# A change to a kernel

A Trainium2 kernel in Tile. Each change is traced through the code before it is run; then its result is given, and at the end why.

## The reference

~~~python
import math
import jax, jax.numpy as jnp
from jax import lax
import numpy as np
D_MODEL = 2048
BATCH = 1
SEQ = 256
DEPTH = 1
N_HEADS = 16
QK_NOPE_DIM = 128
ROPE_DIM = 64
V_HEAD_DIM = 128
Q_LORA_RANK = 512
KV_LORA_RANK = 512
MLA_WIDTH = N_HEADS * V_HEAD_DIM
CONV_WIDTH = D_MODEL
CONV_K = 3
ROPE_THETA = 10000.0
RMS_EPS = 1e-6
BLOCK_Q = 128
IN_SPLIT = [
    Q_LORA_RANK,
    KV_LORA_RANK,
    ROPE_DIM,
    MLA_WIDTH,
    CONV_WIDTH,
    CONV_WIDTH,
    CONV_WIDTH,
    CONV_WIDTH,
    D_MODEL,
    D_MODEL,
]
IN_TOTAL = sum(IN_SPLIT)
kernel_name = "hybrid_mla_shortconv_gated_merge"
def _rmsnorm(x, g):
    xf = x.astype(jnp.float32)
    r = lax.rsqrt(jnp.mean(xf * xf, axis=-1, keepdims=True) + RMS_EPS)
    return (xf * r * g.astype(jnp.float32)).astype(x.dtype)
def _rope_tables(positions):
    inv_freq = ROPE_THETA ** (-jnp.arange(0, ROPE_DIM, 2, dtype=jnp.float32) / ROPE_DIM)
    ang = positions.astype(jnp.float32)[..., None] * inv_freq
    return jnp.cos(ang), jnp.sin(ang)
def _apply_rope(x, cos, sin):
    xf = x.astype(jnp.float32)
    x1, x2 = jnp.split(xf, 2, axis=-1)
    out = jnp.concatenate([x1 * cos - x2 * sin, x1 * sin + x2 * cos], axis=-1)
    return out.astype(x.dtype)
def _causal_mla_attention(q_nope, q_rope, k_nope, k_rope, v):
    b, s, h, _ = q_nope.shape
    nb = s // BLOCK_Q
    scale = 1.0 / math.sqrt(QK_NOPE_DIM + ROPE_DIM)
    qn_blocks = q_nope.reshape(b, nb, BLOCK_Q, h, QK_NOPE_DIM).transpose(1, 0, 2, 3, 4)
    qr_blocks = q_rope.reshape(b, nb, BLOCK_Q, h, ROPE_DIM).transpose(1, 0, 2, 3, 4)
    key_pos = jnp.arange(s, dtype=jnp.int32)
    def one_block(args):
        qn, qr, blk = args
        sc = (jnp.einsum('bqhd,bkhd->bhqk', qn, k_nope)
              + jnp.einsum('bqhr,bkr->bhqk', qr, k_rope)).astype(jnp.float32) * scale
        q_pos = blk * BLOCK_Q + jnp.arange(BLOCK_Q, dtype=jnp.int32)
        mask = key_pos[None, :] <= q_pos[:, None]
        sc = jnp.where(mask[None, None], sc, -jnp.inf)
        p = jax.nn.softmax(sc, axis=-1).astype(v.dtype)
        return jnp.einsum('bhqk,bkhd->bqhd', p, v)
    out = lax.map(one_block, (qn_blocks, qr_blocks, jnp.arange(nb, dtype=jnp.int32)))
    return out.transpose(1, 0, 2, 3, 4).reshape(b, s, h, V_HEAD_DIM)
def setup_inputs(seed: int = 0) -> dict:
    key = jax.random.key(seed)
    ks = jax.random.split(key, 16)
    f32 = jnp.float32
    def w(k, shape, fan_in):
        return jax.random.normal(k, shape, f32) * (fan_in ** -0.5)
    def gain(k, n):
        return 1.0 + 0.02 * jax.random.normal(k, (n,), f32)
    x = jax.random.normal(ks[0], (BATCH, SEQ, D_MODEL), f32)
    start = jax.random.randint(ks[1], (BATCH, 1), 0, 1024, dtype=jnp.int32)
    positions = start + jnp.arange(SEQ, dtype=jnp.int32)[None, :]
    return {
        "x": x,
        "positions": positions,
        "pre_norm_g": gain(ks[2], D_MODEL),
        "w_in": w(ks[3], (D_MODEL, IN_TOTAL), D_MODEL),
        "q_a_norm_g": gain(ks[4], Q_LORA_RANK),
        "w_q_b": w(ks[5], (Q_LORA_RANK, N_HEADS * (QK_NOPE_DIM + ROPE_DIM)), Q_LORA_RANK),
        "kv_a_norm_g": gain(ks[6], KV_LORA_RANK),
        "w_kv_b": w(ks[7], (KV_LORA_RANK, N_HEADS * (QK_NOPE_DIM + V_HEAD_DIM)), KV_LORA_RANK),
        "conv_w": w(ks[8], (CONV_K, CONV_WIDTH), CONV_K),
        "w_o_mla": w(ks[9], (MLA_WIDTH, D_MODEL), MLA_WIDTH),
        "w_o_conv": w(ks[10], (CONV_WIDTH, D_MODEL), CONV_WIDTH),
        "w_out": w(ks[11], (D_MODEL, D_MODEL), D_MODEL),
        "post_norm_g": gain(ks[12], D_MODEL),
    }
def reference(x, positions, pre_norm_g, w_in, q_a_norm_g, w_q_b, kv_a_norm_g, w_kv_b,
              conv_w, w_o_mla, w_o_conv, w_out, post_norm_g):
    b, s, _ = x.shape
    cos, sin = _rope_tables(positions)
    for _layer in range(DEPTH):
        h = _rmsnorm(x, pre_norm_g)
        proj = jnp.einsum('bsd,de->bse', h, w_in)
        cuts = [int(c) for c in np.cumsum(IN_SPLIT)[:-1]]
        (q_a, c_kv, k_rope, z_mla, c_in, b_gate, c_gate, z_conv,
         g_mla, g_conv) = jnp.split(proj, cuts, axis=-1)
        q = jnp.einsum('bsr,re->bse', _rmsnorm(q_a, q_a_norm_g), w_q_b)
        q = q.reshape(b, s, N_HEADS, QK_NOPE_DIM + ROPE_DIM)
        q_nope, q_rope = q[..., :QK_NOPE_DIM], q[..., QK_NOPE_DIM:]
        kv = jnp.einsum('bsr,re->bse', _rmsnorm(c_kv, kv_a_norm_g), w_kv_b)
        kv = kv.reshape(b, s, N_HEADS, QK_NOPE_DIM + V_HEAD_DIM)
        k_nope, v = kv[..., :QK_NOPE_DIM], kv[..., QK_NOPE_DIM:]
        q_rope = _apply_rope(q_rope, cos[:, :, None, :], sin[:, :, None, :])
        k_rope = _apply_rope(k_rope, cos, sin)
        attn = _causal_mla_attention(q_nope, q_rope, k_nope, k_rope, v)
        attn = attn.reshape(b, s, MLA_WIDTH) * jax.nn.silu(z_mla)
        y_mla = jnp.einsum('bse,ed->bsd', attn, w_o_mla)
        u = c_gate * c_in
        u_pad = jnp.pad(u, ((0, 0), (CONV_K - 1, 0), (0, 0)))
        conv = sum(conv_w[k] * u_pad[:, k:k + s] for k in range(CONV_K))
        y_conv = jnp.einsum('bse,ed->bsd', b_gate * conv * jax.nn.silu(z_conv), w_o_conv)
        merged = jax.nn.sigmoid(g_mla) * y_mla + jax.nn.sigmoid(g_conv) * y_conv
        out = jnp.einsum('bsd,de->bse', merged, w_out)
        x = x + _rmsnorm(out, post_norm_g)
    return x
_drawn_inputs = setup_inputs
def setup_inputs(seed=0):
    import zlib
    import numpy as np
    out = dict(_drawn_inputs(seed))
    spreads = {}
    factors = {'q_a_norm_g': 8.0, 'kv_a_norm_g': 8.0, 'post_norm_g': 4.103}
    for name, (base, spread) in spreads.items():
        noise = np.random.default_rng([zlib.crc32(name.encode()), seed]).standard_normal(out[name].shape)
        drawn = base * np.exp(spread * noise) if base else spread * noise
        out[name] = __import__('jax').numpy.asarray(drawn.astype(out[name].dtype))
    for name, factor in factors.items():
        out[name] = (out[name] * factor).astype(out[name].dtype)
    return out
~~~

## The kernel

This version passes the check below. Parts that the changes do not touch are left out, as marked.

~~~python
import math
from contextlib import ExitStack
import numpy as np
import concourse.bass as bass
import concourse.tile as tile
from concourse import mybir
from concourse._compat import with_exitstack
from concourse.masks import make_causal_mask, make_identity
F32 = mybir.dt.float32
F32R = mybir.dt.float32r
I32 = mybir.dt.int32
AF = mybir.ActivationFunctionType
ALU = mybir.AluOpType
PSUM = bass.MemoryType.PSUM
P = 128
S = 256
NT = S // P
D = 2048
KD = D // P
H = 16
# ... lines 21 to 23 left out
R = 512
KR = R // P
HG = 2
NG = H // HG
HV = 4
NV = H // HV
# ... lines 30 to 32 left out
UNIT = 2048
LINE = 32
HALF = UNIT // 2
SQ = S // 4
XW = S + R
PV = {}
# ... lines 39 to 49 left out
def _parts_exact(bits, n):
# ... lines 51 to 53 left out
    for _ in range(n):
# ... lines 55 to 57 left out
        out.append(float(c))
# ... lines 59 to 65 left out
def tile_layer(ctx: ExitStack, tc: tile.TileContext, xw, w0, xb, x, pos, pvec, post_g, wc, wz, wcv, wkr, wqk, wqr, wv, cwr, wsq, xf, out):
# ... lines 67 to 77 left out
    wpool = ctx.enter_context(tc.tile_pool(name="wpool", bufs=1))
    psum = ctx.enter_context(tc.tile_pool(name="psum", bufs=1, space=PSUM))
    dram = ctx.enter_context(tc.tile_pool(name="dram", bufs=1, space=bass.MemoryType.DRAM))
    plan = []
    def add(ap, width=UNIT):
        plan.append((ap, width))
        return len(plan) - 1
    u_qa = [add(xw[i - 3] if i > 2 else None, 2 * XW) for i in range(KD // 2)]
    u_ckv = [add(wc[k]) for k in range(4)]
    u_kr = add(wkr, HALF)
    u_gate, u_head, u_grp = [[0] * 4 for _ in range(NV)], [[0] * 4 for _ in range(H)], {}
    made = {h: [] for h in range(H)}
    for h in range(H):
        g, second = divmod(h, HG)
        if g + 1 < NG:
            made[h].append(("a" if second else "r", g + 1))
    first = [("a", 0), ("r", 0), ("v", 0)]
    order = []
    for h in range(H):
# ... lines 97 to 99 left out
            order += [("z", 4 * (h // HV) + 3)]
        order += (first if h == 0 else []) + [(h, 0), (h, 1), (h, 2)] + made[h] + [(h, 3)]
    for i, j in order:
        if i == "z":
            u_gate[j // 4][j % 4] = add(wz[j // 4, j % 4])
        elif i in ("a", "r", "v"):
# ... lines 106 to 111 stand in the diff
            u_d[c][n][k] = add(wsq[n, c, k])
    out_order = [(0, 0), (0, 1), (1, 0), (1, 1), (0, 2), (1, 2), (0, 3), (1, 3)]
# ... lines 114 to 120 stand in the diff
        if t is None:
            t = wpool.tile([P, UNIT], F32, name=f"raw{i}", tag="raw", bufs=3)
        if i == 0:
            pieces = [(S, XW, w0), (XW, 2 * XW, xb[0])]
        elif i in (1, 2):
            pieces = [(j * XW, (j + 1) * XW, xb[2 * i - 1 + j]) for j in range(2)]
        else:
# ... lines 128 to 134 stand in the diff
            tc.keep_in_program_order(nc.sync.dma_start(out=tables_pi, in_=pos))
        if i == u_ckv[1]:
            tc.keep_in_program_order(nc.sync.dma_start(out=x_tok, in_=x))
    def split_unit(i):
        t, w = raws.pop(i), plan[i][1]
        parts = []
        if i == u_kr:
            t = t[:, :w].rearrange("p (k c) -> p k c", k=KD)
            for h in range(2):
                both = wpool.tile([P, HALF], F32R, name=f"whi{i}_{h}", tag="whi", bufs=5)
                both = both[:, :].rearrange("p (k j c) -> p k j c", k=KD // 2, j=2)
                ks = slice(h * KD // 2, (h + 1) * KD // 2)
                split_act(both[:, :, 0], both[:, :, 1], t[:, ks])
                parts.append(both.rearrange("p k j c -> p k (j c)"))
            splits[i] = parts
            return
        if i <= u_qa[-1]:
            hi, lo = (wpool.tile([P, HALF], F32R, name=f"{o}{i}", tag=o, bufs=5) for o in ("whi", "wlo"))
            for j in range(2):
                k, o = 2 * i + j, j * XW
                src = x_first if k == 0 else t[:, o : o + S]
                split_scaled(x_both, src, k)
                split_act(hi[:, j * R : (j + 1) * R], lo[:, j * R : (j + 1) * R], t[:, o + S : o + XW], True)
            splits[i] = [(hi, lo)]
            return
        for h in range(0, w, HALF):
            n = min(HALF, w - h)
            if u_out[3, 0] <= i < u_out[3, 3]:
                both = spool.tile([P, 2, HALF], F32R, name=f"whl{i}_{h}", tag=LAST[len(last_parts)], bufs=1)
                last_parts.append(both)
                hi, lo = both[:, 0, :], both[:, 1, :]
            else:
                hi = wpool.tile([P, HALF], F32R, name=f"whi{i}_{h}", tag="whi", bufs=5)
                lo = wpool.tile([P, HALF], F32R, name=f"wlo{i}_{h}", tag="wlo", bufs=5)
            split_act(hi[:, :n], lo[:, :n], t[:, h : h + n], i == u_head[0][1], i in (u_grp["r", 0], u_grp["v", 0], u_head[0][0]))
            parts.append((hi, lo))
        splits[i] = parts
    def ahead(i, raw=3, split=1):
        while done["raw"] < min(i + raw, done["end"]):
            load_raw(done["raw"])
            done["raw"] += 1
        while done["split"] < min(i + 1 + split, done["end"]):
            while done["raw"] <= done["split"]:
                load_raw(done["raw"])
                done["raw"] += 1
            split_unit(done["split"])
            done["split"] += 1
    def take(i):
        ahead(i)
        return pieces(splits.pop(i))
    def pieces(parts):
        def piece(j, n):
            o = j * n
            h, o = o // HALF, o % HALF
            return parts[h][0][:, o : o + n], parts[h][1][:, o : o + n]
        return piece
    def bank(name, tag="mm", bufs=4):
        return psum.tile([P, 512], F32, name=name, tag=tag, bufs=bufs)
    def product(ps, a, b, first, last, **kw):
        (ah, al), (bh, bl) = a, b
        matmul(ps, ah, bh, start=first, stop=False, **kw)
        matmul(ps, ah, bl, start=False, stop=False, **kw)
        matmul(ps, al, bh, start=False, stop=last, **kw)
    def first_parts(blocks):
        for ps, w, both, first, _ in blocks:
            matmul(ps[:, :], w[0], both, start=first, stop=False)
    def second_parts(blocks):
        for ps, w, both, _, last in blocks:
            matmul(ps[:, :S], w[1], both[:, :S], start=False, stop=last)
    def split_act(hi, lo, src, keep=False, later=False):
        a = nc.scalar.activation(hi, src, AF.Copy)
        b = nc.vector.tensor_tensor(lo, src, hi.bitcast(F32), op=ALU.subtract)
# ... lines 207 to 213 left out
    def col(name, k=0):
        o, _ = PV[name]
# ... lines 216 to 225 left out
    for _ in range(8):
# ... lines 227 to 236 left out
    def both_tile(n, i):
        return hp.tile([P, 4, 2 * S], F32R, name=f"{n}_both{i}", tag=f"both{i}", bufs=1)
    class Both:
        def __init__(self, n):
            self.tiles = [both_tile(n, i) for i in range(4)]
# ... lines 242 to 273 left out
    def turned(src, via, n, far=None, queue=nc.gpsimd):
# ... lines 275 to 277 left out
        if far is None:
            far = dram.tile([P, P * n], F32, name="far", tag=f"far{n}", bufs=4)[:, :]
# ... lines 280 to 304 left out
        for t, (src, junk) in enumerate(chunks):
# ... lines 306 to 313 left out
    def input_norm():
# ... lines 315 to 319 left out
        rt = temp("r_turned", (P, LINE), bufs=1)
        temp("pad_n", (P, S - LINE), bufs=1)
        nc.vector.transpose(rt[:, :], r_both[:, :])
        far = dram.tile([NT, S // NT], F32, name="far_r")
# ... lines 324 to 337 left out
    for n, shape, bufs in (("qn_hi", (P, HG, S), 1), ("qn_lo", (P, HG, S), 1), ("kn", (P, 2, HG, S), 1), ("qr", (P, HG, S), 2)):
# ... lines 339 to 377 left out
        for dst, src in ((cos_t, n1), (sin_t, n2)):
# ... lines 379 to 388 left out
    def rope(src, dst, keep=False):
        a, b = temp("rp_a", bufs=1), temp("rp_b", bufs=1)
        first = nc.vector.tensor_tensor(a[:, :], src, cos_t[:, :], op=ALU.mult)
# ... lines 392 to 400 left out
        for i, ws, first, last in ((0, wh, True, False), (2, wh, False, False), (0, wl_, False, True)):
# ... lines 402 to 405 left out
    def latent_norm(name, pss, then=None):
# ... lines 407 to 415 left out
        far = dram.tile([P, NT * R], F32, name=f"far_{name}")
        for t in range(NT):
            nc.scalar.activation(f[:, t, :], pss[t][:, :], AF.Copy, scale=r[:, t : t + 1])
            go, _ = turned(f[:, t, :], temp("cw", (P, 512), bufs=2), 4, far[:, t * R : (t + 1) * R], nc.sync)
# ... lines 420 to 423 left out
    def latent_split(name, both, g):
        f = lat_f[name].rearrange("p t (i k x) -> p k t i x", i=4, k=KR)
        for k in range(KR):
            hi, lo = (both[:, k, o : o + S].rearrange("p (t i x) -> p t i x", t=NT, i=4) for o in (0, S))
# ... lines 428 to 434 left out
        ahead(u_qa[i], raw=3 + len(early), split=0)
# ... lines 436 to 467 left out
    def pair(name, shape, bufs=1):
# ... lines 469 to 522 left out
    def make(i, j, *more):
# ... lines 524 to 528 left out
    def scores(h):
# ... lines 530 to 533 left out
        mm = matmul
# ... lines 535 to 543 left out
    def softmax(h, sc, wide_sc, behind):
# ... lines 545 to 548 left out
        for dst, src in ((half, sc[:, P:S]), (wide_half, wide_sc[:, S:])):
            now = nc.scalar.activation(dst[:, :], src, AF.Copy)
            if behind:
                tc.keep_in_program_order(now)
        nc.vector.tensor_tensor(p[:, :P], sc[:, :P], half[:, :], op=ALU.add)
        nc.vector.tensor_tensor(p[:, :P], p[:, :P], mask[:, :P], op=ALU.add)
        nc.vector.tensor_tensor(p[:, P:], wide_sc[:, :S], wide_half[:, :], op=ALU.add)
        nc.vector.tensor_tensor(p[:, P:], p[:, P:], mask[:, P:], op=ALU.add)
        mx, sm, rs = temp("mx", (P, NT)), temp("sm", (P, NT)), temp("rs", (P, NT))
        nb = temp("nb", (P, NT))
        for t in range(NT):
            o = slice(t * P, (2 * t + 1) * P)
            nc.vector.reduce_max(mx[:, t : t + 1], p[:, o], axis=mybir.AxisListType.X)
        nc.vector.tensor_scalar(nb[:, :], mx[:, :], -SCALE, None, op0=ALU.mult)
        for t in range(NT):
            o = slice(t * P, (2 * t + 1) * P)
            nc.scalar.activation(
                p[:, o], p[:, o], AF.Exp, bias=nb[:, t : t + 1], scale=SCALE,
# ... lines 567 to 572 left out
        go, come = turned(p[:, :], temp("via", (P, 3 * P), bufs=1), 3)
        go()
        return p, lambda: come(p[:, :])
    def turn(p):
        pt = temp("pt", (P, 2, 3 * P), F32R, 1)
        hi, lo = (pt[:, j : j + 1, :].rearrange("p o (k q) -> p (o k) q", k=3) for j in range(2))
        split_act(quarters(hi), quarters(lo), by_rows(p[:, :], 3), True)
        return pt
    def values(h, pt):
# ... lines 582 to 585 left out
        both = o[:, :].rearrange("p (i q) -> p i q", i=2)
        mm = matmul
        mm(both, vv[0][:, 0, vs], pt[:, :, :S], start=True, stop=False)
        yield
        mm(o[:, :S], vv[1][:, 0, vs], pt[:, 0, :S], start=False, stop=False)
        mm(o[:, P:S], vv[1][:, 1, vs], pt[:, 0, S:], start=False, stop=False)
        mm(both[:, :, P:], vv[0][:, 1, vs], pt[:, :, S:], start=False, stop=True)
        at = at_t[:, h // HV, :, :].rearrange("p t (i k x) -> p t i k x", i=4, k=HV)[:, :, :, j, :]
        f = temp("f")
        whole(f[:, :], o)
        nc.vector.tensor_tensor(at, f[:, :].rearrange("p (t i x) -> p t i x", t=NT, i=4), at, op=ALU.mult)
        if j == HV - 1:
            g = h // HV
            tc.keep_in_program_order(
                nc.gpsimd.dma_start(out=far_at[g][:, :], in_=at_f[:, 4 * g : 4 * g + 4, :].rearrange("p k s -> p (k s)"))
            )
    at_t = at_f[:, :, :].rearrange("p (v t k) s -> p v t (k s)", v=NV, t=NT)
    far_at, far_cv, far_m = (
        [dram.tile([P, NT * 512], F32, name=f"far_{n}{g}") for g in range(4)] for n in ("at", "cv", "m")
# ... lines 605 to 612 left out
    def gates(v, i):
        if i == 0:
            z_ps["now"] = [bank(f"z{v}_{t}") for t in range(NT)]
        quarter(z_ps["now"], take(u_gate[v][i]), i)
    def gates_done(v):
        for t in range(NT):
            ps, g, r = z_ps["now"][t], at_t[:, v, t, :], r_col[:, t : t + 1]
            nc.scalar.activation(g, ps[:, :], AF.Sigmoid, scale=r)
            now = nc.vector.scalar_tensor_tensor(g, ps[:, :], r, g, op0=ALU.mult, op1=ALU.mult)
            if v == 0:
                tc.keep_in_program_order(now)
    def gates_turn(v, t):
        g = at_t[:, v, t, :]
        go, come = turned(g, temp("cw", (P, 512), bufs=2), 4)
        go()
        return lambda: come(g)
    cv_t = cv_f[:, :, :].rearrange("p (j t k) s -> p j t (k s)", j=4, t=NT)
    cv_ps = {}
    def channels(h, i):
        if i == 0:
# ... lines 633 to 638 stand in the diff
            ps, r = cv_ps["now"][t], r_col[:, t : t + 1]
            w, u = cv_w[:, t, :], cv_t[:, j, t, :]
            if n == 0:
                nc.scalar.activation(u, ps[:, :], AF.Copy, scale=r)
            elif n == 1:
                nc.vector.scalar_tensor_tensor(u, ps[:, :], r, u, op0=ALU.mult, op1=ALU.mult)
            elif n == 2:
# ... lines 646 to 651 left out
    def channels_join(j, t):
# ... lines 653 to 655 left out
        go, _ = turned(u, via, 4, far_cv[j][:, 512 * t : 512 * (t + 1)])
        go()
        return lambda: None
    def taps(j, t):
        u, parts = cv_t[:, j, t, :], []
        def bring(dst, src):
            tc.keep_in_program_order(nc.gpsimd.dma_start(out=dst, in_=src))
        for d in (1, 2):
# ... lines 664 to 669 left out
            parts.append(m[:, :])
# ... lines 671 to 674 left out
        def join(dst, a, b, op):
            tc.keep_in_program_order(nc.vector.tensor_tensor(dst, a, b, op=op))
# ... lines 677 to 680 left out
        join(parts[0], parts[0], parts[1], ALU.add)
# ... lines 682 to 684 left out
        join(u, u, parts[0], ALU.add)
        yield
    cv_w = bp.tile([P, NT, 512], F32, name="cv_w")
    KH = KD // 2
    FORMS = ("11", "5", "6", "7", "22", "3", "12")
    far_form = {n: dram.tile([P, KH * 2 * P], F32, name=f"far_form{n}") for n in FORMS}
    def make_forms():
        kq = KH // 2
        for c in range(2):
# ... lines 694 to 700 left out
            for i in range(2):
                for k in range(kq):
                    x = area[:, i, k, :]
                    nc.vector.scalar_tensor_tensor(
                        x, x, col("pre_g", KH * i + kq * c + k), r_x[:, :], op0=ALU.mult, op1=ALU.mult
# ... lines 706 to 709 left out
            u, w, f7, f3 = (
# ... lines 711 to 714 left out
            def part(n, src, sign=1.0):
                f = early_pool.tile([P, kq, 2, P], F32R, name=f"form{n}_{c}", tag="form", bufs=2)
                hi, lo = f[:, :, 0, :], f[:, :, 1, :]
                nc.scalar.activation(hi, src, AF.Copy, scale=sign)
                if sign == 1.0:
                    nc.vector.tensor_tensor(lo, src, hi.bitcast(F32), op=ALU.subtract)
                else:
                    nc.vector.scalar_tensor_tensor(lo, src, sign, hi.bitcast(F32), op0=ALU.mult, op1=ALU.subtract)
# ... lines 723 to 728 left out
            todo = (
                ("11", a11, 1.0, None), ("22", a22, 1.0, None), ("12", a12, 1.0, (u, a22, a21, ALU.subtract)),
                ("5", u, 1.0, (w, u, a11, ALU.add)), ("6", w, -1.0, (f7, a11, a21, ALU.subtract)),
                ("7", f7, 1.0, (f3, w, a12, ALU.subtract)), ("3", f3, 1.0, None),
            )
            for n, src, sign, following in todo:
                go = part(n, src, sign)
                if following:
                    tt(*following)
                yield
# ... lines 739 to 745 stand in the diff
                out=form[n][:, :, :, :].rearrange("p k j c -> p (k j c)").bitcast(F32), in_=far_form[n][:, :]
            )
        )
    form_steps = make_forms()
    tap, coming, ps_by_head = None, [], {}
    def arrive():
        coming.pop(0)()
    def score(h, later=False):
        made_here = scores(h)
        def rest():
            ps_by_head[h], come = made_here(later)
            coming.append(come)
        return rest if later else rest()
    for h in range(H):
        v, at = divmod(h, HV)
        if h == H - 2:
# ... lines 762 to 769 stand in the diff
                if v == 0 and i == 0:
                    ckv_come()
                elif v == 0 and i == 1:
                    key_rope()
                elif v == 0 and i == 2:
                    latent_split("qa", qa, "q_g")
                elif v and i == 0:
                    arrive()
                elif v and i == 1:
                    pt = turn(ps_by_head.pop(h - 1))
                    next(tap)
                elif v and i == 2:
                    o = values(h - 1, pt)
                    next(o)
                    finish_all(make("v", v))
# ... lines 785 to 793 left out
        if h == 0:
            ahead(u_grp["r", 0])
            for i in first:
                finish_all(make(*i))
        if at == 2:
# ... lines 799 to 802 left out
        if at in (1, 3) and h < H - 1:
            arrive()
        if at == 0:
            coming.append(gates_turn(v, 0))
        channels(h, 1)
        if at == 0:
            arrive()
            coming.append(gates_turn(v, 1))
        else:
            pt = turn(ps_by_head.pop(h - 1))
        if h == H - 2:
            score(h + 1)
        if at == 2 or h == H - 1:
            next(tap)
        if at == 2:
            arrive()
        if 0 < h < 8:
            next(form_steps)
        channels(h, 2)
# ... lines 822 to 829 stand in the diff
        for g in steps:
            next(g)
        if not at:
            arrive()
            if v:
                coming.append(channels_join(v - 1, 0))
        ahead_by_one = at in (0, 2) and h < H - 2
# ... lines 837 to 839 left out
        if h == H - 1:
            pt = turn(ps_by_head.pop(h))
# ... lines 842 to 844 left out
        if at == 2 or h == H - 1:
            next(tap)
        while len(coming) > ahead_by_one and h < H - 1:
            arrive()
        if h == H - 1:
            finish_all(values(h, pt))
        if at == 3:
            coming.append(channels_join(v, 1))
        if at == 1:
            tap = taps(v, 1)
            next(tap)
        elif at == 3 and h + 1 < H or h == H - 2:
            tap = taps(v, 0)
            next(tap)
    coming.append(channels_join(3, 0))
    while coming:
        arrive()
    bstack.close()
    fstack.close()
# ... lines 864 to 880 stand in the diff
        return wides.tile([P, 512], F32, name=name, tag=tag, bufs=bufs)
    kept = {}
    def keep(key, t):
        kept[key] = dram.tile([P, 512], F32, name="kept_" + "_".join(map(str, key)))
        queue = nc.gpsimd if key[0] == "m" else nc.scalar
        tc.keep_in_program_order(queue.dma_start(out=kept[key][:, :], in_=t[:, :]))
    def again(key, t):
        tc.keep_in_program_order(nc.gpsimd.dma_start(out=t[:, :], in_=kept[key][:, :]))
    seq, pending, now = [], {}, [0]
    def later(n, fn):
        pending.setdefault(now[0] + n, []).append(fn)
    def unit(load=None, split=None, mm=None, after=None):
        seq.append([load, split, mm, after])
    def plain(i, pss, both, kk, after=None):
        def load():
            if done["raw"] <= i:
                load_raw(i)
                done["raw"] += 1
        def split():
            if done["split"] <= i:
                split_unit(i)
                done["split"] += 1
            return pieces(splits.pop(i))
        def mm(w):
            if kk == 0:
                pss.extend(bank(f"sq{i}_{t}") for t in range(NT))
            for t in range(NT):
                for k4 in range(4):
                    a = [both(4 * kk + k4)[:, o + t * P : o + (t + 1) * P] for o in (0, S)]
                    product(pss[t][:, :], a, w(k4, 512), kk == 0 and k4 == 0, kk == 3 and k4 == 3)
        unit(load, split, mm, after)
    def block(c, n, both, afters, last):
        pss = []
        out = []
        for kk in range(4):
# ... lines 916 to 925 stand in the diff
        def split():
            for i in range(len(far)):
                for t in range(NT):
                    o = i * 1024 + t * 512
                    split_turned(box[0][:, o : o + 512], both[first + i], t)
        return [load, split, None, None]
    def split_turned(src, both, t):
        ts, lo = slice(t * P, (t + 1) * P), slice(t * P + S, (t + 1) * P + S)
        split_act(quarters(both[:, :, ts]), quarters(both[:, :, lo]), by_rows(src, 4))
# ... lines 935 to 939 left out
    def branch_block(c, both, n, combine):
        sums_of[n, c] = []
        def last(pss):
            for t in range(NT):
                sums_of[n, c].append(pss[t])
                meet((n, c), t, combine)
        return block(c, n, lambda k: both[k // 4][:, k % 4, :], {}, last)
# ... lines 947 to 952 left out
    def fetch():
        if wanted:
            c, t = wanted.pop(0)
            fetched[c, t] = wide(f"m{c}_{t}", "y", 2)
            again(("m", c, t), fetched[c, t])
    def merge(nc_, t):
        n, c = nc_
        g, m = gate_of[n, c, t], fetched.pop((c, t))
        nc.vector.tensor_tensor(g[:, :], sums_of[n, c][t][:, :], g[:, :], op=ALU.mult)
        nc.vector.tensor_tensor(m[:, :], m[:, :], g[:, :], op=ALU.add)
        go, _ = turned(m[:, :], g[:, :], 4, far_m[c][:, 512 * t : 512 * (t + 1)])
        go()
        fetch()
    sums_of, gate_of = {}, {}
    def paired(i, n, c, combine):
# ... lines 968 to 993 stand in the diff
            tag, bufs = {"X": ("st", 1), "Z": ("cv", 2), "Y": ("o", 1)}[b]
            def go(w):
                if first and u == 0:
                    banks[b] = bank(f"s{b}{i}", tag=tag, bufs=bufs)
                for k4 in range(4):
                    k = 4 * u + k4
                    a = (form[f][:, k, 0, :], form[f][:, k, 1, :])
                    more = {} if first else {"skip_group_check": True}
                    product(banks[b][:, :], a, w(k4, 512), first and k == 0, k == KH - 1, **more)
            return go
        def copy(name, b):
            res[name] = wide(f"s{name}{i}", name)
            nc.scalar.activation(res[name][:, :], banks[b][:, :], AF.Copy)
        def plus(name, b):
            nc.vector.tensor_tensor(res[name][:, :], res[name][:, :], banks[b][:, :], op=ALU.add)
        def gate(name, b, t, sign, src=None):
            g = res[name]
            nc.scalar.activation(g[:, :], (g if src is None else src)[:, :], AF.Sigmoid, scale=sign)
            gate_of[n + 2, c + b, t] = g
            meet((n + 2, c + b), t, combine)
        def done_c():
            copy("c", "X")
            later(1, lambda: plus("c", "Z"))
            later(2, lambda: gate("c", 1, 1, -1.0))
        def done_x():
            res["d"] = wide(f"sd{i}", "d")
            gate("d", 0, 1, 1.0, banks["X"])
        def done_z():
            plus("b", "Z")
            later(1, lambda: gate("b", 1, 0, -1.0))
        def done_y():
# ... lines 1025 to 1100 stand in the diff
        fetch()
# ... lines 1102 to 1121 stand in the diff
        now[0] = j
        while j + 3 - (done["split"] - u_out[0, 0]) > len(seq) and done["split"] < u_out[0, 0] + 2:
            split_unit(done["split"])
            done["split"] += 1
        w = ready.pop(j)
        if seq[j][2]:
            seq[j][2](w)
        for fn in pending.pop(j, []):
# ... lines 1130 to 1138 stand in the diff
            k = 4 * kk + k4
            m = m_b[kk]
            product(ps[:, :], (m[:, k4, ts], m[:, k4, t * P + S : (t + 1) * P + S]), w(k4, 512), k == 0, k == KD - 1)
    def out_products(pss, w, kk):
        for t in range(NT):
            out_product(pss[t], t, w, kk)
    pss = [[bank(f"out{c}_{t}") for t in range(NT)] for c in range(2)]
    for i, (c, kk) in enumerate(out_order[:4]):
        w = take(u_out[c, kk])
        if i == 0:
            last_m[0]()
        out_products(pss[c], w, kk)
    main.close()
    op = ctx.enter_context(tc.tile_pool(name="op", bufs=1))
    xr = op.tile([P, NT, D], F32, name="xr")
# ... lines 1154 to 1160 stand in the diff
        nc.scalar.activation(junk[:, :], ps[:, :], AF.Square, accum_out=ssq[:, t, c : c + 1])
        if c == 3 and t:
            return ps
        og_now = nc.vector.tensor_tensor(og[:, t, cs], ps[:, :], gb[:, cs], op=ALU.mult)
        if c == 3:
            tc.keep_in_program_order(og_now)
    last = []
# ... lines 1168 to 1172 left out
    def normed(t, a, b, rr):
        cs = slice(a, b)
        r = nc.vector.scalar_tensor_tensor(
            og[:, t, cs], og[:, t, cs], rr[:, 0:1], xr[:, t, cs], op0=ALU.mult, op1=ALU.add
        )
        tc.keep_in_program_order(r)
    def store(t, a, b, src):
        tc.keep_in_program_order(nc.sync.dma_start(out=out[t * P : (t + 1) * P, a:b], in_=src))
# ... lines 1181 to 1185 left out
    def finish_by_two(t, ps):
        fins = [bank(f"fin{i}", tag=tag, bufs=1)[:, :S] for i, tag in enumerate(("st", "o"))]
        cuts = [(512 + S * i, 512 + S * (i + 1)) for i in range(2)]
        for fin, (a, b) in zip(fins, cuts):
            matmul(fin, ident[:, :], xr[:, t, a:b], start=True, stop=False)
# ... lines 1191 to 1194 left out
        for i, (fin, (a, b)) in enumerate(zip(fins, cuts)):
# ... lines 1196 to 1202 left out
        store(t, 512, 1024, o[:, :])
        normed(t, 1536, 2048, rr)
        store(t, 1536, 2048, og[:, t, cs])
    for i, (c, kk) in enumerate(out_order[4:6]):
        w = take(u_out[c, kk])
# ... lines 1208 to 1213 stand in the diff
        for kk in range(4) if c == 2 else (3,):
            out_products(pss[c], take(u_out[c, kk]), kk)
        for t in range(NT):
            out_block(c, t, pss[c][t])
    nc.vector.reduce_sum(part[:, :], ssq[:, :, :3], axis=mybir.AxisListType.X)
    nc.vector.tensor_scalar(part[:, :], part[:, :], 1.0 / D, EPS, op0=ALU.mult, op1=ALU.add)
    pss = [bank(f"out3_{t}") for t in range(NT)]
    for t in range(NT):
        for kk in range(4):
            if t == 0:
                last.append(take(u_out[3, kk]))
            out_product(pss[t], t, last[kk], kk)
# ... lines 1226 to 1234 left out
def kernel(x, positions, pre_norm_g, w_in, q_a_norm_g, w_q_b, kv_a_norm_g, w_kv_b,
# ... lines 1236 to 1247 left out
    wq = w_q_b.reshape(R, H, DN + DR)
    wkv = w_kv_b.reshape(R, H, DN + DV)
# ... lines 1250 to 1261 left out
    for name, (o, n) in PV.items():
# ... lines 1263 to 1265 left out
    arrays = {
# ... lines 1267 to 1270 left out
        "pos": np.repeat(arr(positions).reshape(4, SQ), 32, axis=0),
        "pvec": np.concatenate([pv, np.zeros((P, -PV_N % LINE), np.float32), xt[0]], axis=1),
        "post_g": arr(post_norm_g).reshape(1, D),
        "wc": c_kv.reshape(4, 4, P, R).transpose(0, 2, 1, 3).reshape(4, P, UNIT),
        "wz": z.reshape(4, 4, P, 4, 512).transpose(3, 0, 2, 1, 4).reshape(4, 4, P, UNIT),
        "wcv": np.stack([
            w.reshape(4, 4, P, 4, 512).transpose(3, 0, 2, 1, 4).reshape(4, 4, P, UNIT)
            for w in (c_g, c_in, b_g, z_c)
        ], axis=1).reshape(H, 4, P, UNIT),
# ... lines 1280 to 1284 left out
        "wsq": np.stack([
            w.reshape(4, 4, P, 4, 512).transpose(3, 0, 2, 1, 4).reshape(4, 4, P, UNIT)
            for w in (g_m, g_c, w_o_mla, w_o_conv, w_out)
        ]),
        "xf": xt.reshape(2, KD // 2, P, S).transpose(0, 2, 1, 3).reshape(2, P, UNIT),
# ... lines 1290 to 1292 left out
    for name, a in arrays.items():
        ins[f"{name}_dram"] = a
        args.append(
            nc.dram_tensor(f"{name}_dram", a.shape, mybir.dt.from_np(a.dtype), kind="ExternalInput").ap()
        )
    args.append(nc.dram_tensor("out_dram", (S, D), F32, kind="ExternalOutput").ap())
# ... lines 1299 to 1302 left out
~~~

## The check

Each version is built for the chip and then run in the instruction-level simulator with its race detector on. The run must end, and the outputs must be finite and agree with the reference within bounds. A version can fail by a data race, a semaphore race, a deadlock, NaN or inf, wrong values, a read of memory that it has not written, or a refusal by the build. The simulator fills memory that was never written with NaN and refuses most reads of bytes that still belong to an earlier tile. Tile gives a tile its slot at its first write; tiles of one tag take their slots in the order in which the code first writes them, while other ready work may be reordered; a deadlock over slots is found when the kernel is built.

## Change 1, to the kernel above

~~~diff
--- before.py
+++ after.py
@@ -106,6 +106,7 @@
             u_grp[i, j] = add({"a": wqk, "r": wqr, "v": wv}[i][j], R if i == "r" else UNIT)
         else:
             u_head[i][j] = add(wcv[i, j])
+    u_first = [add(wsq[0, 0, k]) for k in range(2)]
     u_d = [[[None] * 4 for n in range(4)] for c in range(4)]
     for n, c in [(n, c) for n in (2, 3) for c in range(4)]:
         for k in range(4):
@@ -114,7 +115,7 @@
     out_order += [(c, k) for c in (2, 3) for k in range(4)]
     u_out = {ck: add(wsq[4, ck[0], ck[1]]) for ck in out_order}
     raws, splits, early = {}, {}, {}
-    done = {"raw": 0, "split": 0, "end": u_d[0][2][0]}
+    done = {"raw": 0, "split": 0, "end": u_first[1] + 1}
     def load_raw(i):
         ap, w = plan[i]
         t = early.get(i)
@@ -128,7 +129,7 @@
             pieces = [(0, w, ap)]
         for a, b, piece in pieces:
             d = nc.sync.dma_start(out=t[:, a:b], in_=piece)
-            if i >= u_d[0][2][0]:
+            if i >= u_first[0]:
                 tc.keep_in_program_order(d)
         raws[i] = t
         if i == u_qa[5]:
@@ -633,6 +634,8 @@
             cv_ps["now"] = [bank(f"cv{h}_{t}", tag="cv", bufs=2) for t in range(NT)]
         quarter(cv_ps["now"], take(u_head[h][i]), i)
         if i == 3:
+            if h == H - 1:
+                ahead(u_first[0])
             channels_done(*divmod(h, 4))
     def channels_done(j, n):
         for t in range(NT):
@@ -739,7 +742,7 @@
                 go()
         while True:
             yield
-    form = {}
+    form, sums = {}, {}
     def bring_form(n):
         tc.keep_in_program_order(
             nc.sync.dma_start(
@@ -762,8 +765,9 @@
             estack.close()
             lstack.close()
             fleft = main.enter_context(tc.tile_pool(name="fleft", bufs=1, reuse_waits="tile"))
-            for n in ("11", "5"):
-                form[n] = fleft.tile([P, KH, 2, P], F32R, name=f"form_{n}", tag=f"f{n}", bufs=1)
+            form["11"] = fleft.tile([P, KH, 2, P], F32R, name="form_11", tag="f11", bufs=1)
+            for u in range(2):
+                early[u_first[u]] = sums["rt", u] = fleft.tile([P, UNIT], F32, name=f"first_rt{u}", tag=f"rt{u}", bufs=1)
         if at == 0:
             for i in range(4):
                 gates(v, i)
@@ -822,8 +826,8 @@
         if h < 8:
             next(form_steps)
             next(form_steps)
-        if h >= H - 2:
-            bring_form(("11", "5")[h - (H - 2)])
+        if h == H - 2:
+            bring_form("11")
         steps = [make(*i, *([at == 3] if i[0] == "a" else [])) for i in made[h]]
         if at:
             steps.append(values(h - 1, pt))
@@ -864,17 +868,21 @@
     right = ctx.enter_context(ExitStack())
     wides = right.enter_context(tc.tile_pool(name="wides", bufs=1, side="right", reuse_waits="tile"))
     spool = right.enter_context(tc.tile_pool(name="spool", bufs=1, side="right", reuse_waits="tile"))
-    LAST = ("rt1", "rb0", "rb1", "rc0", "rc1", "f6")
+    LAST = ("f5", "f6", "rb0", "rc0", "rc1", "rb1")
     last_parts = []
     def form_tile(pool, n):
         return pool.tile([P, KH, 2, P], F32R, name=f"form_{n}", tag=f"f{n}", bufs=1)
-    def sum_tile(name, tag):
-        pool = fleft if tag == "rt0" else spool
-        return pool.tile([P, UNIT], F32, name=name, tag=tag, bufs=1)
-    sums = {tag: sum_tile(f"first_{tag}", tag) for tag in ("rt0", "rt1", "rb0", "rb1")}
+    def sum_tile(name, tag, u):
+        pool = fleft if tag == "rt" else spool
+        return pool.tile([P, UNIT], F32, name=name, tag=f"{tag}{u}", bufs=1)
+    def first_sums(tag):
+        for u in range(2):
+            sums[tag, u] = sum_tile(f"first_{tag}{u}", tag, u)
+    form["5"] = form_tile(spool, "5")
+    first_sums("rb")
     for n in ("3", "12"):
         form[n] = form_tile(spool, n)
-    sums.update({tag: sum_tile(f"first_{tag}", tag) for tag in ("rc0", "rc1")})
+    first_sums("rc")
     for n in ("6", "7", "22"):
         form[n] = form_tile(spool, n)
     def wide(name, tag, bufs=1):
@@ -916,10 +924,14 @@
             plain(u_d[c][n][kk], pss, both, kk, (lambda: last(pss)) if kk == 3 else afters.get(kk))
             out.append(seq.pop())
         return out
-    def turned_unit(far, both, first, queue=nc.sync):
+    def turned_unit(far, both, first, tag=None, queue=nc.sync):
         box = []
         def load():
-            t = wpool.tile([P, UNIT], F32, name=f"turned{len(seq)}_{first}", tag="raw", bufs=3)
+            name = f"turned{len(seq)}_{both.name}{first}"
+            if tag:
+                t = spool.tile([P, UNIT], F32, name=name, tag=tag, bufs=1)
+            else:
+                t = wpool.tile([P, UNIT], F32, name=name, tag="raw", bufs=3)
             for i, f in enumerate(far):
                 tc.keep_in_program_order(queue.dma_start(out=t[:, i * 1024 : (i + 1) * 1024], in_=f[:, :]))
             box.append(t)
@@ -968,26 +980,28 @@
         banks, raw, res = {}, {}, {}
         def load(b, k, tag):
             def go():
-                t = sums.pop(tag) if tag in sums else sum_tile(f"b{i}_{b}_{k}", tag)
+                t = sums.pop((tag, k % 2)) if (tag, k % 2) in sums else sum_tile(f"b{i}_{b}_{k}", tag, k % 2)
                 tc.keep_in_program_order(nc.sync.dma_start(out=t[:, :], in_=wsq[n, c + b, k]))
                 raw[b, k] = t
             return go
-        def split(name, src, plus):
+        def add_by_transfer(dst, b, k):
+            tc.keep_in_program_order(nc.gpsimd.dma_start(out=dst[:, :], in_=wsq[n, c + b, k], accum_op=ALU.add))
+        def split(name, u, src, plus, then):
             def go():
+                if i == 0 and name == "Q1":
+                    raw[src] = sums.pop(("rt", u))
+                    return pieces(splits.pop(u_first[u]))
                 t = raw[src]
-                if plus and name[:2] != "V7":
+                if plus:
                     nc.vector.tensor_tensor(t[:, :], t[:, :], raw[plus][:, :], op=ALU.add)
-                if name[:2] == "V5":
-                    k = plus[1]
-                    tc.keep_in_program_order(
-                        nc.gpsimd.dma_start(out=raw[1, k][:, :], in_=wsq[n, c + 1, 2 + k], accum_op=ALU.add)
-                    )
                 out = []
                 for h in range(2):
-                    hi = wpool.tile([P, HALF], F32R, name=f"shi{i}_{name}_{h}", tag="whi", bufs=5)
-                    lo = wpool.tile([P, HALF], F32R, name=f"slo{i}_{name}_{h}", tag="wlo", bufs=5)
+                    hi = wpool.tile([P, HALF], F32R, name=f"shi{i}_{name}{u}_{h}", tag="whi", bufs=5)
+                    lo = wpool.tile([P, HALF], F32R, name=f"slo{i}_{name}{u}_{h}", tag="wlo", bufs=5)
                     split_act(hi[:, :], lo[:, :], t[:, h * HALF : (h + 1) * HALF])
                     out.append((hi, lo))
+                if then:
+                    add_by_transfer(raw[then[0], u], then[1], 2 + u)
                 return pieces(out)
             return go
         def mm(b, f, u, first, last):
@@ -1025,76 +1039,66 @@
             plus("a", "Y")
             later(1, lambda: gate("a", 0, 0, 1.0))
         items = [
-            ("Q1", (0, 0), "rt", None, "11", "X", True, False, lambda: copy("a", "X")),
-            ("V5", (0, 0), None, (1, 0), "5", "Z", True, False, None),
-            ("V6", (0, 0), None, (1, 2), "6", "X", False, False, lambda: copy("b", "X")),
-            ("V7", (1, 0), None, (1, 2), "7", "X", False, False, done_c),
-            ("V4", (0, 0), None, (0, 2), "22", "X", False, True, done_x),
+            ("Q1", (0, 0), None, None, "11", "X", True, False, lambda: copy("a", "X")),
+            ("V5", (0, 0), (1, 0), (1, 1), "5", "Z", True, False, None),
+            ("V6", (0, 0), (1, 2), (0, 0), "6", "X", False, False, lambda: copy("b", "X")),
+            ("V7", (1, 0), None, None, "7", "X", False, False, done_c),
             ("V3", (1, 2), None, None, "3", "Z", False, True, done_z),
+            ("V4", (0, 0), None, None, "22", "X", False, True, done_x),
             ("Q2", (0, 2), None, None, "12", "Y", True, True, done_y),
         ]
-        loads = {"Q1": ((0, 0), "rt"), "V5": ((1, 0), "rb"), "V6": ((1, 2), "rc"), "V4": ((0, 2), "rb")}
         out = {}
-        for name, (nb, k), _, p, f, b, first, last, after in items:
-            us = []
-            for u in range(2):
-                ld = None
-                if name in loads:
-                    (ln, lk), tag = loads[name]
-                    ld = load(ln, lk + u, f"{tag}{u}")
-                us.append([
-                    ld, split(f"{name}{u}", (nb, k + u), p and (p[0], p[1] + u)), mm(b, f, u, first, last),
-                    after if u else None,
-                ])
-            out[name] = us
+        for name, (nb, k), p, then, f, b, first, last, after in items:
+            out[name] = [
+                [
+                    None,
+                    split(name, u, (nb, k + u), p and (p[0], p[1] + u), then and ((1 if name == "V5" else 0), then[0] if name == "V6" else 1)),
+                    mm(b, f, u, first, last), after if u else None,
+                ]
+                for u in range(2)
+            ]
+        out["load"] = load
         return out
+    ORDER = ("Q1", "V5", "V6", "V7", "V3", "V4", "Q2")
     def interleave(s, after):
-        for name in ("Q1", "V5", "V6", "V7", "V4", "V3", "Q2"):
+        for name in ORDER:
             seq.extend(s[name])
             seq.extend(after.get(name, []))
     class Late(list):
-        def __init__(self, make):
+        def __init__(self, name, make):
             list.__init__(self, [None] * 4)
-            self.make = make
+            self.name, self.make = name, make
         def __getitem__(self, i):
             if list.__getitem__(self, i) is None:
                 self[i] = self.make(i)
             return list.__getitem__(self, i)
     make_identity(nc, ident[:, :])
-    at_b, cv_b = (Late(lambda i, n=n: both_tile(n, i)) for n in ("at", "cv"))
-    at_u = [turned_unit(far_at[i : i + 1], at_b, i) for i in range(4)]
-    cv_u = [turned_unit(far_cv[i : i + 1], cv_b, i) for i in range(4)]
+    at_b, cv_b = (Late(n, lambda i, n=n: both_tile(n, i)) for n in ("at", "cv"))
+    at_u = [turned_unit(far_at[a:b], at_b, a) for a, b in ((0, 2), (2, 3), (3, 4))]
+    cv_u = [turned_unit(far_cv[a:b], cv_b, a) for a, b in ((0, 2), (2, 4))]
     p = [branch_block(c, at_b, 2, weigh) for c in range(4)]
     v = [branch_block(c, cv_b, 3, merge) for c in range(4)]
     s0, s1, s2, s3 = (paired(i, *a) for i, a in enumerate(((0, 0, weigh), (0, 2, weigh), (1, 0, merge), (1, 2, merge))))
-    def with_form(u, n):
-        old = u[0]
-        u[0] = lambda: (old and old(), bring_form(n))
-    for u, n in ((s0["V6"][0], "6"), (s0["V6"][1], "7"), (p[1][0], "22"), (s0["V4"][0], "3"), (s0["V4"][1], "12")):
-        with_form(u, n)
+    M_TAGS = ("f7", "f3", "f22", "f12")
+    m_b = Late("m", lambda i: spool.tile([P, 4, 2 * S], F32R, name=f"m_both{i}", tag=M_TAGS[i], bufs=1))
+    m_load = [turned_unit(far_m[a:b], m_b, a, tag, nc.gpsimd) for a, b, tag in ((0, 2, "rc0"), (2, 3, "rc1"), (3, 4, "rb1"))]
     interleave(s0, {
-        "Q1": at_u[:1] + p[0][:1] + at_u[1:2] + p[0][1:2] + at_u[2:3] + p[0][2:3], "V5": at_u[3:] + p[0][3:],
-        "V6": p[1][:1], "V7": p[1][1:2], "V4": p[1][2:3], "Q2": p[1][3:],
+        "Q1": at_u[:1] + p[0][:2], "V5": at_u[1:2] + p[0][2:3] + at_u[2:3] + p[0][3:],
+        "V6": p[1][:1], "V7": p[1][1:2], "V3": p[1][2:3], "V4": p[1][3:],
     })
-    interleave(s1, {"Q1": p[2][:2], "V5": p[2][2:3], "V6": p[2][3:], "V7": p[3][:2], "V3": p[3][2:3], "Q2": p[3][3:]})
+    interleave(s1, {"Q1": p[2][:2], "V5": p[2][2:], "V7": p[3][:1], "V3": p[3][1:2], "V4": p[3][2:3], "Q2": p[3][3:]})
     interleave(s2, {
-        "Q1": cv_u[:1] + v[0][:1] + cv_u[1:2] + v[0][1:2], "V5": cv_u[2:3] + v[0][2:3], "V6": cv_u[3:] + v[0][3:],
-        "V7": v[1][:2], "V3": v[1][2:3], "Q2": v[1][3:],
+        "Q1": cv_u[:1] + v[0][:2], "V5": cv_u[1:] + v[0][2:], "V7": v[1][:1], "V3": v[1][1:2], "V4": v[1][2:3], "Q2": v[1][3:],
     })
-    M_TAGS = ("f7", "f22", "f3", "f12")
-    m_b = Late(lambda i: spool.tile([P, 4, 2 * S], F32R, name=f"m_both{i}", tag=M_TAGS[i], bufs=1))
-    m_load = [turned_unit(far_m[c : c + 1], m_b, c, nc.gpsimd) for c in range(3)]
-    interleave(s3, {
-        "Q1": v[2][:2], "V5": v[2][2:3], "V6": v[2][3:], "V7": v[3][:1], "V3": v[3][1:2],
-    })
-    seq.extend(v[3][2:])
+    interleave(s3, {"Q1": v[2][:2], "V5": v[2][2:], "V7": v[3][:1], "V3": v[3][1:2], "V4": v[3][2:3]})
+    seq.extend(v[3][3:])
     def also(u, fn):
         old = u[3]
         u[3] = lambda: (old and old(), fn())
-    for (l, m) in ((s3["V5"][1], 0), (s3["V6"][1], 1), (v[3][2], 2)):
-        also(l, m_load[m][0])
-    for (l, m) in ((s3["V4"][0], 0), (v[3][1], 1), (v[3][3], 2)):
-        also(l, m_load[m][1])
+    for u, m in ((s3["V7"][1], 0), (v[3][2], 1)):
+        also(u, m_load[m][0])
+    for u, m in ((s3["V4"][1], 0), (v[3][3], 1)):
+        also(u, m_load[m][1])
     def first_fetches(order):
         wanted.extend(order)
         fetch()
@@ -1102,20 +1106,38 @@
     also(s2["V6"][1], lambda: first_fetches([(0, 1), (0, 0), (1, 0), (1, 1)]))
     also(s3["V6"][1], lambda: first_fetches([(2, 1), (2, 0), (3, 0), (3, 1)]))
     done["end"] = len(plan)
-    nl = ns = 0
+    pos = {id(u): i for i, u in enumerate(seq)}
+    at_split = lambda u: max(0, pos[id(u)] - 2)
+    raw_units = [u for u in seq if u[0]]
+    loads = []
+    for i, u in enumerate(raw_units):
+        loads.append((at_split(u), at_split(raw_units[i - 3]) + 1 if i > 2 else -1, u[0]))
+    for i in range(len(raw_units), len(raw_units) + 3):
+        loads.append((len(seq) + i, at_split(raw_units[i - 3]) + 1, lambda: (load_raw(done["raw"]), done.update(raw=done["raw"] + 1))))
+    sets = (s0, s1, s2, s3)
+    AHEAD = 8
+    for i, q in enumerate(sets):
+        for name, b, k, tag, freed in (
+            ("Q1", 0, 0, "rt", "V4"), ("V5", 1, 0, "rb", "Q2"), ("V6", 1, 2, "rc", "V3"), ("Q2", 0, 2, "rb", "V7"),
+        ):
+            for u in range(2):
+                if i == 0 and name == "Q1":
+                    continue
+                need = at_split(q[name][u])
+                by = q if name == "Q2" else sets[i - 1] if i else None
+                free = at_split(by[freed][u]) + 1 if by else -1
+                loads.append((need, max(free, need - AHEAD), q["load"](b, k + u, tag)))
+    for name, n in (("V5", "5"), ("V6", "6"), ("V7", "7"), ("V3", "3"), ("V4", "22"), ("Q2", "12")):
+        need = pos[id(s0[name][0])]
+        loads.append((need - 1, need - AHEAD, lambda n=n: bring_form(n)))
+    loads.sort(key=lambda l: (max(l[1], -1), l[0]))
+    ns = 0
     ready = {}
-    for j in range(len(seq)):
-        while nl < len(seq):
-            if sum(1 for q in seq[j + 1 : nl + 1] if q[0]) > 4:
-                break
-            if seq[nl][0]:
-                seq[nl][0]()
-            nl += 1
-        if nl == len(seq):
-            left = sum(1 for q in seq[j + 1 :] if q[0])
-            while left + done["raw"] - u_out[0, 0] < 3:
-                load_raw(done["raw"])
-                done["raw"] += 1
+    for j in range(-1, len(seq)):
+        while loads and loads[0][1] <= j:
+            loads.pop(0)[2]()
+        if j < 0:
+            continue
         while ns < min(j + 3, len(seq)):
             ready[ns] = seq[ns][1]()
             ns += 1
@@ -1130,9 +1152,11 @@
             fn()
         if seq[j][3]:
             seq[j][3]()
+    for l in loads:
+        l[2]()
     assert not pending
     assert not wanted and not fetched
-    last_m = turned_unit(far_m[3:4], m_b, 3, nc.gpsimd)
+    last_m = m_load[2]
     def out_product(ps, t, w, kk):
         ts = slice(t * P, (t + 1) * P)
         for k4 in range(4):
@@ -1154,7 +1178,6 @@
     og = op.tile([P, NT, D], F32, name="og")
     gb = op.tile([P, D], F32, name="gb")
     nc.scalar.dma_start(out=gb[:, :], in_=post_g.to_broadcast([P, D]))
-    nc.scalar.dma_start(out=xr[:, :, :], in_=x)
     def out_block(c, t, ps):
         cs = slice(512 * c, 512 * c + 512)
         junk = op.tile([P, 512], F32, name=f"junk{c}_{t}", tag="junk", bufs=2)
@@ -1208,6 +1231,7 @@
         if i == 0:
             last_m[1]()
         out_products(pss[c], w, kk)
+    nc.scalar.dma_start(out=xr[:, :, :], in_=x)
     for c in range(3):
         if c == 2:
             pss.append([bank(f"out{c}_{t}") for t in range(NT)])
~~~

### Trace

1. The diff, in order.
- `u_first` adds two plan entries for `wsq[0,0,0..1]`; `done["end"]` and the program-order test move to them.
- `channels(H-1, 3)` calls `ahead(u_first[0])`.
- `sums` is created beside `form`. `fleft` now holds f11, rt0 and rt1; f5 moves to `spool`, and `bring_form` at H-1 goes away.
- `LAST` is retagged and `sums` keys become `(tag, u)`.
- `turned_unit` takes a tag and up to two far tiles.
- `split` gains `then`, a gpsimd accumulate DMA.
- `items` are reordered: V3 now precedes V4.
- The interleaves of s0 to s3 and of `m_load` change.
- The load loop becomes a sorted list `loads`.
- `last_m = m_load[2]`, and the `xr` load moves later.

2. Algebra of the weight sums: does each unit see the same operand as before? Take (0,u)=B11, (1,u)=B12, (0,2+u)=B21, (1,2+u)=B22.
- V5 makes B11+B12. Its `then` becomes `(1, 1)`, so `add_by_transfer(raw[1,u], 1, 2+u)` makes B12+B22, which V7 reads.
- V6 adds B22, giving B11+B12+B22. Its `then` becomes `(0, 0)`, so B21 is added to `raw[0,u]`, which V4 reads with no further add.
- Each accumulate is emitted after the split that reads the old value. Tile orders both sides, which the Trainium skill requires for an accumulating DMA beside another access to the same bytes.

The operands agree.

3. Banks X and Z with V3 before V4: `done_c` copies X after V7[1], and `later(1, plus("c","Z"))` needs Z to hold V5 only. The unit after V7[1] is a p or v unit in all four sets (`p[1][1:2]`, `p[3][:1]`, `v[1][:1]`, `v[3][:1]`). The add therefore comes before V3[0]'s matmuls into Z. `done_z` then adds V5+V3 to b, and `done_x` reads Q1+V6+V7+V4. This closes.

4. "mm" banks, four of them: p[2]'s first unit needs two of them free, and the last gate for p[0] is a. `done_y` runs after Q2[1] of s0, and its `later(1)` falls on s1's Q1[0]. p[2][0] comes after Q1[1], so no slot cycle arises there. p[1] has its sums at p[1][3] before Q2, and p[3][0] is after V7 of s1. This closes.

5. Load list: can a split meet a missing `raw` key? The key is `max(free, need - 8)`, so `free <= need` is required.
- rb for V5: `free = pos(Q2[u])-1` of the previous set, `need = pos(V5[u])-2`. At least Q1[0], Q1[1] and two more units lie between.
- rb for Q2 is freed by V7 of the same set. rc is freed by the previous set's V3, and rt by its V4.
- Raw units: `free = pos(raw[i-3])-1`, no larger than `need`.

For j=-1 the loads with key -1 run first, and each later load is emitted before the splits of its j. Set 0's Q1 uses `early` tiles through `load_raw`, then `sums.pop(("rt",u))`. This closes.

6. Space: `fleft` keeps three 8 KiB tiles, and `spool` exchanges rt1 for f5, also 8 KiB. There is no growth. `pos` is rebound only after its last use in `load_raw`.

7. Slots for m: rc0 is taken after s3's V7[1]. At that j the splits have reached j+2, which is V3[0], the last reader of rc0. f7 is taken at V4[1], after V7. f3 and f22 come later than V3 and V4. No cycle is seen.

8. Who writes far_m before each `m_load` reads it? `merge` writes `far_m[c][:, 512*t : 512*(t+1)]` when both the sums and the gate exist. The body of `meet` is left out, but `merge` indexes `gate_of[n, c, t]`, so it cannot run before `gate` has stored that entry.

m_load[0] reads far_m[0] and far_m[1] after s3's V7[1]. Column 0 gets its last gate (a of s2) at s3's Q1[0]; column 1 gets its sums at v[1][3], after s2's Q2. Both are written first.

9. m_load[1] reads far_m[2] after `v[3][2]`. The tail of `seq` is now: V7[0], V7[1], v[3][0], V3[0], V3[1], v[3][1], V4[0], V4[1], v[3][2], Q2[0], Q2[1], v[3][3]. For s3, n=1 and c=2.
- Column 2, t=1 is gate d, run by `done_x` after V4[1]. That half is written before v[3][2].
- Column 2, t=0 is gate a: `done_y` does `plus("a","Y")`, then `later(1, lambda: gate("a", 0, 0, 1.0))`. `done_y` runs after Q2[1], so the gate and its `merge` run at v[3][3].

The write of `far_m[2][:, 0:512]` is thus emitted three units after the DMA `in_=f[:, :]` that reads all 1024 columns. In the old order v[3][2] followed Q2[1], and pending functions run before `seq[j][3]`, so the write came first. Here the load is emitted earlier.

10. Could something still order them correctly? Tile takes dependencies from program order, so the later write waits for the earlier read, and the read is pinned by `keep_in_program_order`. No other line fills far_m[2]'s t=0 half; the fetch order [(2,1),(2,0),...] confirms that (2,0) is merged after (2,1). Because Tile orders the pair, no race is reported. The read returns bytes never written, filled with NaN in the simulator.

11. Path onward: the t=0 half of the rc1 tile is split at v[3][3] by `m_load[1][1]` into `m_both2`, since `box` keeps the tile already loaded. `out_product` for t=0, kk=2 multiplies it, so NaN enters all of rows 0 to 127 of the output.

12. `xr` moves after the first output products and before its printed readers `normed` and `finish_by_two`; Tile orders it. It is harmless.

13. Weighing: algebra, banks, slots and load keys close on the printed lines. The far_m[2] read ahead of its t=0 write is certain on every schedule, because both come from fixed emission order. It should show as NaN spreading through the last product; naming it a read of unwritten memory is the near alternative. A build refusal or deadlock is not indicated by the printed lines.

Verdict before the run: it produces NaN or inf (chance of passing: 4 in 100).

### Result

The version produced NaN or inf.

~~~text
NonfiniteError: far_m2_650 has 65536 nan elements, 50%
~~~

## Trying a fix

Steps 9 and 10 found this fault. The message's 65536 nan elements are 128 by 512, 50% of the 128 by 1024 `far_m2`: its t=0 half, loaded by `m_load[1][0]` before the last `merge` writes it. That `merge` must be emitted before the load.

~~~diff
--- before.py
+++ after.py
@@ -1091,6 +1091,6 @@
         "Q1": cv_u[:1] + v[0][:2], "V5": cv_u[1:] + v[0][2:], "V7": v[1][:1], "V3": v[1][1:2], "V4": v[1][2:3], "Q2": v[1][3:],
     })
-    interleave(s3, {"Q1": v[2][:2], "V5": v[2][2:], "V7": v[3][:1], "V3": v[3][1:2], "V4": v[3][2:3]})
-    seq.extend(v[3][3:])
+    interleave(s3, {"Q1": v[2][:2], "V5": v[2][2:], "V7": v[3][:1], "V3": v[3][1:2]})
+    seq.extend(v[3][2:])
     def also(u, fn):
         old = u[3]
~~~

With `v[3][2]` directly after `Q2[1]`, the pending gate of `done_y` and its `merge` run there before `seq[j][3]` issues the load, and the split stays one unit later. `far_m[0]`, `far_m[1]` and `far_m[3]` are already read after their writes. Load keys are computed from `seq`, so they follow the move, and no tile is added. The remaining risk is a slot cycle or a second fault hidden behind the NaN; neither shows in the printed lines. Chance of passing: 84 in 100.

The patched version passed the check.

The run confirms that the half of `far_m[2]` is now written before `m_load[1][0]` reads it, and no second fault showed; the patched version was not run on a chip. The patch cures the fault. It gives up `v[3][2]` between `V4` and `Q2` in `s3`. The split does not "stay" one unit later, as the try has it: before the patch it came three units after the load, and now it comes one unit after. That the gate calls `merge` at once rests on the body of `meet`, which is left out; the pass agrees with it. Another place is the load itself, hung on `v[3][3]` with its split following.

## Why change 1 failed

The deciding rule is from the code and the check: Tile takes dependencies from program order, so a read emitted before its write is kept before it, and memory never written is NaN. Before the change, `seq.extend(v[3][2:])` after `Q2[1]` protected these lines, since pending functions run before `seq[j][3]`.

A chip would be harmed: it would multiply whatever DRAM held there, not the merged half.

The trace in hindsight. Step 9 decided it: the read sits three units before the t=0 write, a count that holds.

Step 8 is false where it says column 0 gets its last gate at "s3's Q1[0]". The unit after `Q2[1]` in `s2` is `v[1][3]`, from `"Q2": v[1][3:]`, so the gate fires there; its conclusion, written before the load, stands.

Step 8's reading of `meet` rested on left-out lines, covered by `merge` indexing `gate_of`. The result settles step 13's doubt between NaN and a named unwritten read: the checker stopped on `far_m2`. Step 11's spread to rows 0 to 127 was not run. The pass of the patched version, whose only edit puts `v[3][2]` after `Q2[1]`, bears out step 9's order.

To carry over. When units in a software-ordered sequence are reshuffled, place each deferred callback (`later`) at its actual next unit, and check that every load of an array is still emitted after each write whose data it needs.
